# A change to a kernel

A Trainium2 kernel in Tile for eight cores. Each change is traced through the code before it is run; then its result is given, and at the end why.

## The inputs

From the reference program:

~~~python
D_MODEL = 1024
BATCH = 1
SEQ = 512
DEPTH = 2
MEM_LEN = 256
N_EVEN = (DEPTH + 1) // 2
N_ODD = DEPTH // 2
MIX_WIDTH = D_MODEL
EPS = 1e-6
Q_BLOCK = 128
HGRN_DIM = 128
HGRN_WIDTH = MIX_WIDTH // 2
HGRN_HEADS = HGRN_WIDTH // HGRN_DIM
HGRN_CHUNK = 64
DIFF_WIDTH = MIX_WIDTH - HGRN_WIDTH
DIFF_HEADS = 4
DIFF_V_DIM = DIFF_WIDTH // DIFF_HEADS
DIFF_QK_DIM = DIFF_V_DIM // 2
FOX_WIDTH = MIX_WIDTH // 2
FOX_HEADS = 8
FOX_DIM = FOX_WIDTH // FOX_HEADS
CONV_CH = MIX_WIDTH - FOX_WIDTH
CONV_WIDTH = 31
XATTN_HEADS = 4
XATTN_DIM = D_MODEL // XATTN_HEADS
D_FF = 2816
EVEN_IN = 4 * HGRN_WIDTH + 3 * DIFF_WIDTH
EVEN_SPLITS = [HGRN_WIDTH, 2 * HGRN_WIDTH, 3 * HGRN_WIDTH, 4 * HGRN_WIDTH,
               4 * HGRN_WIDTH + DIFF_WIDTH, 4 * HGRN_WIDTH + 2 * DIFF_WIDTH]
ODD_IN = 3 * FOX_WIDTH + FOX_HEADS + 2 * CONV_CH
ODD_SPLITS = [FOX_WIDTH, 2 * FOX_WIDTH, 3 * FOX_WIDTH, 3 * FOX_WIDTH + FOX_HEADS,
              3 * FOX_WIDTH + FOX_HEADS + CONV_CH]
~~~

The reference program's inputs, by name, type and shape, before any split over the cores:

~~~text
x: bfloat16 [1, 512, 1024]
mem: bfloat16 [1, 256, 1024]
ffn_norm_pre: bfloat16 [2, 2, 1024]
ffn_norm_post: bfloat16 [2, 2, 1024]
ffn_w_gate: bfloat16 [2, 2, 1024, 2816]
ffn_w_up: bfloat16 [2, 2, 1024, 2816]
ffn_w_down: bfloat16 [2, 2, 2816, 1024]
mix_norm_pre: bfloat16 [2, 1024]
mix_norm_post: bfloat16 [2, 1024]
even_w_in: bfloat16 [1, 1024, 3584]
even_w_out: bfloat16 [1, 1024, 1024]
hgrn_lb_logits: bfloat16 [1, 512]
hgrn_norm_g: bfloat16 [1, 512]
diff_lambda: bfloat16 [1, 4, 64]
diff_norm_g: bfloat16 [1, 512]
odd_w_in: bfloat16 [1, 1024, 2568]
odd_w_out: bfloat16 [1, 1024, 1024]
fox_f_bias: bfloat16 [1, 8]
conv_w: bfloat16 [1, 31, 512]
conv_b: bfloat16 [1, 512]
conv_ln_g: bfloat16 [1, 512]
conv_ln_b: bfloat16 [1, 512]
xattn_norm_pre: bfloat16 [2, 1024]
xattn_norm_post: bfloat16 [2, 1024]
mem_norm_g: bfloat16 [2, 1024]
xattn_w_q: bfloat16 [2, 1024, 1024]
xattn_w_kv: bfloat16 [2, 1024, 2048]
xattn_w_o: bfloat16 [2, 1024, 1024]
~~~

## The kernel

This version passes the check below. Parts that the changes do not touch are left out, as marked.

~~~python
import math
import numpy as np
import concourse.bass as bass
import concourse.tile as tile
from concourse import mybir
F32 = mybir.dt.float32
BF = mybir.dt.bfloat16
HF = mybir.dt.float16
ACT = mybir.ActivationFunctionType
ALU = mybir.AluOpType
AX = mybir.AxisListType
G8 = [list(range(8))]
# ... lines 13 to 42 left out
def kernel(tc, ins, outs):
    nc = tc.nc
    out = outs[0]
    V, S, P, T, Y = nc.vector, nc.scalar, nc.gpsimd, nc.tensor, nc.sync
    from contextlib import ExitStack
    es = ExitStack()
    with es:
        cst = es.enter_context(tc.tile_pool(name="cst", bufs=1))
# ... lines 51 to 57 left out
        def after(a, b, sync=False):
            cls = mybir.DependencyClass.Sync if sync else mybir.DependencyClass.NoSync
            tc.add_manual_dep(a.ins, b.ins.name, mybir.DependencyInfo(cls, mybir.DependencyReason.DATA), reason="order")
        st = {"act": None, "tab": None, "gate": None, "order": None}
        LE, SI = "natural_log_exp_and_others", "silu_and_others"
        def act_set(name):
            if st["tab"] == name:
                return
            p = S.preload_act_table_set(name)
            if st["act"] is not None:
# ... lines 68 to 70 left out
        def act(name=None, **kw):
# ... lines 72 to 75 left out
            i = S.activation(**kw)
# ... lines 77 to 80 left out
        def hot(t, n, follow):
            for k in range(n):
                i = T.matmul(t, lhsT=ident, rhs=tro[:, 0:256], start=True, stop=True)
                if k == 0:
                    after(i, follow)
        def behind(i):
            if st["order"] is not None:
                after(i, st["order"])
                st["order"] = None
        def pdma(**kw):
            i = P.dma_start(**kw)
            if st["gate"] is not None:
                after(i, st["gate"], True)
            return i
        def ydma(**kw):
            i = Y.dma_start(**kw)
            if st["gate"] is not None:
# ... lines 98 to 105 left out
        S.dma_start(out=cf[:], in_=cdram[:, :])
# ... lines 107 to 194 left out
        def rstd(sq, n, nm, bias=None, keep=None, follow=None, warm=(0, None)):
            ssp = smps(f"ss{nm}")
            hot(ssp[:, 0:256], *warm)
            for c in range(8):
                st["ss"] = T.matmul(ssp[:, 0:32 * n], lhsT=ones[:], rhs=sq[:, :, c, :], start=(c == 0), stop=(c == 7))
                if c == 0 and follow is not None:
                    after(st["ss"], follow)
# ... lines 202 to 205 left out
            kw = {} if bias is None else {"bias": bias[:]}
# ... lines 207 to 216 left out
        def post_norm(y, g, nm, half, h0=0, n=2, out=None, warm=(0, None)):
# ... lines 218 to 224 left out
            V.tensor_tensor(out=hT[:, hs] if out is None else out, in0=hT[:, hs], in1=yg[:, 0:n], op=ALU.add)
        def new_hn(nm):
            return ap.tile([128, 2, 8, 32], HF, name=f"hn{nm}", tag="hn", bufs=2)
        class Raw:
# ... lines 229 to 232 left out
            def prep(self, follow=None):
                self.hg = ap.tile([128, 2, 8, 32], F32, name=f"hgr{self.nm}", tag="ex", bufs=1)
                i = V.tensor_tensor(out=self.hg[:], in0=hT[:], in1=gb(self.g, 2), op=ALU.mult)
                if follow is not None:
                    after(i, follow)
            def start(self, h):
                st["hn"] = V.tensor_tensor(out=self.hn[:, h:h + 1], in0=hT[:, h:h + 1], in1=gb(self.g, 1), op=ALU.mult)
            def exchange(self):
# ... lines 241 to 243 left out
                return tc.collective(replica_groups=G8, shared_outs=[t[:] for t in self.ev] + [self.btc[:]], sems=4)
            def send(self, cc, h):
                self.inc = cc.remote_dma_broadcast_einops(self.ev[h][:], self.hn[:, h], remote_sem=cc.sems[h], repeat="R p c f -> S p R c f")
            def send_b(self, cc, h):
                self.inc = cc.remote_dma_broadcast_einops(self.bt[h], self.b[h], remote_sem=cc.sems[2 + h], repeat="R p f -> S p R f")
            def wait(self, cc, h):
                cc.wait_inc(cc.sems[h], self.inc, acquire=[self.ev[h][:]])
            def wait_b(self, cc, h):
                cc.wait_inc(cc.sems[2 + h], self.inc, acquire=[self.bt[h]])
# ... lines 253 to 279 left out
            def scale(self, h0=0, n=1, bias=None, follow=None):
                hs, nm = slice(h0, h0 + n), f"{self.nm}{h0}"
                sq = self.sqp.pop(h0, None) or self.square(hT[:, hs], f"sqp{nm}", n)
                self.b[h0] = rstd(sq[:, 0:n], n, f"p{nm}", bias=bias, keep=f"b{h0}", follow=follow)
                return self.b[h0]
        class Entry:
            def __init__(self, g, nm):
                self.g, self.nm, self.hn, self.ev = g, nm, new_hn(nm), [None, None]
            def half(self, h):
                pre_norm(self.g, f"{self.nm}{h}", self.hn, h, 1)
                ev = ap.tile([128, 8, 8, 32], HF, name=f"ev{self.nm}{h}", tag=f"ev{h}", bufs=1)
                with tc.collective(replica_groups=G8, shared_outs=[ev[:]], sems=1) as cc:
                    inc = cc.remote_dma_broadcast_einops(ev[:], self.hn[:, h], remote_sem=cc.sems[0], repeat="R p c f -> S p R c f")
                    cc.wait_inc(cc.sems[0], inc, acquire=[ev[:]])
# ... lines 294 to 302 left out
        def columns(ent, follow):
            bp = smps("bcp")
            row = ent.btc[:].rearrange("p r h t -> p (r h t)")
            for b in range(4):
                i = T.matmul(bp[:, b:b + 1], lhsT=row[0:1, b * 128:(b + 1) * 128], rhs=one512[0:1, 0:1], start=True, stop=True)
                if b == 0:
                    after(i, follow)
# ... lines 310 to 320 left out
        def local_mm2(w, rhs, nm, warm=(0, None)):
            st["lm"], res = None, []
            for d in range(2):
                o = mmps(f"lm{nm}{d}")
                if d == 0:
                    hot(o[:, 0:256], *warm)
# ... lines 327 to 334 left out
        def local_mm(w, rhs, nm, n=8, warm=(0, None)):
            st["lm"] = None
            o = mmps(f"lm{nm}")
            hot(o[:, 0:256], *warm)
# ... lines 339 to 345 left out
        def gu(l, j, ev, f, follow=None, warm=0):
# ... lines 347 to 349 left out
            hot(p[:, 0:256], warm, follow)
            for q, w in enumerate((wg, wu)):
                for c in range(8):
                    i = T.matmul(p[0:m, q * 256:(q + 1) * 256], lhsT=w[:, c, f * 128:f * 128 + m], rhs=ev[:, :, c, :],
                                 start=(c == 0), stop=(c == 7))
                    if q == c == 0 and follow is not None:
                        after(i, follow)
# ... lines 357 to 360 left out
        def ffn(l, j, ent, nxt, during=lambda: None, fin=None, then=None, mid=lambda: None, late=lambda: None):
# ... lines 362 to 365 left out
            for h in range(2):
                ev = ent.ev[h]
                for f in range(3):
                    m = 128 if f < 2 else 96
                    if ent.ahead is not None and h == f == 0:
# ... lines 371 to 390 left out
            for h in range(2):
                snd = ap.tile([128, 8, 8, 32], HF, name=f"snd{nm}{h}", tag=f"snd{h}", bufs=1)
                rcv = ap.tile([128, 8, 8, 32], HF, name=f"rcv{nm}{h}", tag=f"rcv{h}", bufs=1)
                for dp in range(4):
# ... lines 395 to 405 left out
                    if dp == 3:
                        ia = S.copy(out=o[:, 0], in_=src[:, 0])
                        iv = V.tensor_copy(out=o[:, 1], in_=pds[1][:].rearrange("p (d r t) -> p d r t", d=2, r=8)[:, 1])
                    elif dp % 2 == 0:
                        ia = S.copy(out=o, in_=src)
                    else:
                        iv = V.tensor_copy(out=o, in_=src)
                    if h == 1 and ia is not None:
# ... lines 414 to 418 left out
                    if h == 0 and ia is not None:
                        after(ia, st["silu"])
                    if h == 0 and iv is not None:
                        after(iv, st["hh"])
                with tc.collective(replica_groups=G8, shared_outs=[rcv[:]], sems=1) as cc:
                    inc = cc.remote_dma_broadcast_einops(rcv[:], snd[:], remote_sem=cc.sems[0], rearrange="R p S c f -> S p R c f")
                    cc.wait_inc(cc.sems[0], inc, acquire=[rcv[:]])
                rcvs.append(rcv)
            def total(h, n=0):
                yps = mmps(f"ys{nm}")
                hot(yps[:, 0:256], n, st["ss"] if h else st["dd"])
# ... lines 430 to 433 left out
            if isinstance(nxt, Raw):
                nxt.prep(st["hh"] if l == j == 0 else st["mark", 0])
                with nxt.exchange() as cc:
# ... lines 437 to 443 left out
                    nxt.scale(0, follow=st["ss"])
# ... lines 445 to 449 left out
                    if callable(then):
# ... lines 451 to 453 left out
                        nxt.scale(1, follow=nxt.ahead[2])
                    else:
                        p = gu(*then, nxt.ev[0], 0, st["ss"], 6)
                        nxt.ahead = (p, st["mk"])
                        nxt.scale(1, follow=st["gul"])
# ... lines 459 to 466 left out
            with tc.collective(replica_groups=G8, shared_outs=[o[:] for o in oas], sems=2) as cc:
# ... lines 468 to 471 left out
                for h in range(2):
                    cc.wait_inc(cc.sems[h], incs[h], acquire=[oas[h][:]])
            for k, o in enumerate(oas):
                for q in range(4):
                    w = (Y, S)[q % 2].dma_start(out=out[0].rearrange("(r h t) (q f) -> h q t r f", r=8, h=2, q=4)[k, q], in_=o[32 * q:32 * q + 32])
# ... lines 477 to 499 left out
            ln = ap.tile([128, 1], F32, name=f"lno{h}", tag="nma", bufs=4)
            act(out=ln[:], in_=co[:], func=ACT.Ln, scale=1.0 / 1024, bias=epsb[:])
            rs = ap.tile([128, 1], F32, name=f"rso{h}", tag="nma", bufs=4)
            act(out=rs[:], in_=ln[:], func=ACT.Exp, scale=-0.5, bias=lnh[:])
            return pt, rs
        def residual_tp():
            pt = mmps("ptr")
            for h in range(2):
                for c in range(8):
                    q, o = c // 2, 256 * h + (c % 2) * 128
                    i = T.matmul(pt[32 * q:32 * q + 32, o:o + 128], lhsT=st["hTh"][:, h, c, :], rhs=identh, start=True, stop=True, tile_position=(0, 32 * q))
                    if h == c == 0:
                        after(i, st["sum"])
            xT = ap.tile([128, 512], F32, name="xT", tag="rse", bufs=1)
            S.copy(out=xT[:], in_=pt[:])
            st["xT"] = xT
        def load_big(dram, nm, tag="wl", bufs=2):
            w = wp.tile([128, 8, 1024], BF, name=f"w{nm}", tag=tag, bufs=bufs)
            for h in range(4):
                ydma(out=w[:, 2 * h:2 * h + 2, :], in_=dram[256 * h:256 * h + 256].rearrange("(c p) f -> p c f", p=128))
            return w
        kvs = {}
        mem = {}
        gM = cst.tile([128, 16], BF, name="gM")
        def mem_prep():
            mt = ap.tile([128, 2, 1024], BF, name="mt", tag="arg", bufs=1)
            ydma(out=mt[:], in_=ins["mem"][0].rearrange("(b p) d -> p b d", p=128))
            VM = cst.tile([16, 128], BF, name="VM")
            ydma(out=VM[:], in_=ins["mem_norm_g"][:, :].rearrange("l (c p) -> (l c) p", p=128))
            mem["mt"], mem["VM"] = mt, VM
        def mem_norm():
            mt = mem["mt"]
            tpg = smps("tpg", (128, 16), BF)
            after(T.transpose(tpg[:], mem["VM"][:], ident[0:16, 0:16]), st["gu", 0])
            V.tensor_copy(out=gM[:], in_=tpg[:])
            ssm = cst.tile([128, 2], F32, name="ssm")
            jnk = ap.tile([128, 1024], BF, name="jnk", tag="hg", bufs=2)
            for b in range(2):
                act(out=jnk[:], in_=mt[:, b, :], func=ACT.Square, accum_out=ssm[:, b:b + 1])
            P.tensor_scalar(out=ssm[:], in0=ssm[:], scalar1=1.0 / 1024, scalar2=EPS, op0=ALU.mult, op1=ALU.add)
            P.tensor_tensor(out=ssm[:], in0=ssm[:], in1=mhalf[:], op=ALU.pow)
            mh = ap.tile([128, 2, 1024], HF, name="mh", tag="ST", bufs=1)
            for b in range(2):
                V.tensor_scalar(out=mh[:, b, :], in0=mt[:, b, :], scalar1=ssm[:, b:b + 1], scalar2=None, op0=ALU.mult)
            mem["h"] = mh
        def mem_tp():
            mem["tp"] = []
            for b in range(2):
                tp = ps.tile([128, 8, 128], HF, name="tpm", tag="mm", bufs=6)
                for c in range(8):
                    i = T.transpose(tp[:, c, :], mem["h"][:, b, c * 128:(c + 1) * 128], identh)
                    if b == c == 0:
                        after(i, st["ss"])
                mem["tp"].append(tp)
        def mem_out():
            mnT = ap.tile([128, 8, 256], HF, name="mnT", tag="mn1", bufs=1)
            for b in range(2):
                i = S.copy(out=mnT[:, :, b * 128:(b + 1) * 128], in_=mem["tp"][b][:])
                for q in st["act"]:
                    after(i, q)
            mem["n"], mem["g"] = mnT, gM
        def load_kv(l):
            w = wp.tile([128, 8, 256], BF, name=f"wkv{l}", tag="wkv", bufs=1)
            ydma(out=w[:, :, 0:128], in_=ins["xattn_w_kv"][l, :, bass.ds(pid * 128, 128)].rearrange("(c p) f -> p c f", p=128))
# ... lines 564 to 581 stand in the diff
            kv = ap.tile([128, 512], HF, name=f"kvo{l}", tag=("xq", "kvo1")[l], bufs=1)
            S.copy(out=kv[:], in_=pk[:])
            kvs["own", l] = kv
        def mem_exchange(l):
            kv = kvs["own", l]
            kva = cst.tile([128, 8, 512], HF, name=f"kva{l}")
            with tc.collective(replica_groups=G8, shared_outs=[kva[:]], sems=1) as cc:
                inc = cc.remote_dma_broadcast_einops(kva[:], kv[:], remote_sem=cc.sems[0], repeat="R p f -> S p R f")
                cc.wait_inc(cc.sems[0], inc, acquire=[kva[:]])
            kvs[l] = kva
        def xattn(l, ymix, wq, wo, ent):
            nm = f"x{l}"
            kva = kvs[l]
            q = Raw(gain("xpre", l), ggain("mx", l), nm)
            q.prep(st["pt"])
            q.join(ymix, gain("mpost", l), False, 0, 2, (3, st["le"]))
            hn = q.hn
            fol = st["ss"]
            bq = q.scale(0, 2, lns)
            ent.prep()
            qp = local_mm(wq, lambda k: hn[:, :, k, :], f"q{nm}", warm=(14, fol))
            qT = ap.tile([128, 8, 64], HF, name=f"qT{nm}", tag="xq", bufs=1)
            for c in range(0, 8, 4):
                V.tensor_tensor(out=qT[:, c:c + 4].rearrange("p c (h t) -> p h c t", h=2), in0=qp[:, :, c:c + 4],
                                in1=bq.rearrange("p (h t) -> p h t", h=2).unsqueeze(2).to_broadcast([128, 2, 4, 32]), op=ALU.mult)
            sp = mmps(f"sx{nm}")
            hot(sp[:, 0:256], 6, st["le"])
            for hd in range(4):
                hp, h2 = hd // 2, hd % 2
                for i in range(2):
                    sx = T.matmul(sp[hp * 64:hp * 64 + 64, h2 * 256:(h2 + 1) * 256], lhsT=qT[:, 2 * hd + i, :], rhs=kva[:, 2 * hd + i, 0:256],
                             start=(i == 0), stop=(i == 1))
            nmx = ap.tile([128, 2], F32, name=f"nmx{nm}", tag="nmx", bufs=1)
            for h2 in range(2):
                V.tensor_reduce(out=nmx[:, h2:h2 + 1], in_=sp[:, h2 * 256:(h2 + 1) * 256], axis=AX.X, op=ALU.max, negate=True)
            pe = ap.tile([128, 2, 256], HF, name=f"pe{nm}", tag="xpe", bufs=1)
            rsum = ap.tile([128, 2], F32, name=f"rsum{nm}", tag="xrs", bufs=1)
            for h2 in range(2):
                act(out=pe[:, h2, :], in_=sp[:, h2 * 256:(h2 + 1) * 256], func=ACT.Exp, bias=nmx[:, h2:h2 + 1], accum_out=rsum[:, h2:h2 + 1])
            for h2 in range(2):
# ... lines 622 to 628 stand in the diff
            pT = ap.tile([128, 4, 128], HF, name=f"pT{nm}", tag="xpT", bufs=1)
            V.tensor_copy(out=pT[:], in_=tp[:])
            for hd in range(4):
                hp, h2 = hd // 2, hd % 2
                for i in range(2):
                    c = 2 * hd + i
                    for sc in range(2):
                        ox = T.matmul(op[:, c * 64:(c + 1) * 64], lhsT=kva[:, c, 256 + sc * 128:256 + sc * 128 + 128],
                                 rhs=pT[:, h2 * 2 + sc, hp * 64:hp * 64 + 64], start=(sc == 0), stop=(sc == 1))
            oT = ap.tile([128, 8, 64], HF, name=f"oT{nm}", tag="xo", bufs=1)
            V.tensor_copy(out=oT[:, 0:4], in_=op[:, 0:256].rearrange("p (c t) -> p c t", c=4))
            S.copy(out=oT[:, 4:8], in_=op[:, 256:512].rearrange("p (c t) -> p c t", c=4))
            yp = local_mm(wo, lambda k: oT[:, k, :], f"o{nm}", warm=(5, ox))
            with ent.exchange() as cc:
                for h in range(2):
                    ent.join(yp[:, h:h + 1], gain("xpost", l), False, h, 1, (3, st["ss"] if h else st["le"]))
                    ent.send(cc, h)
                ent.wait(cc, 0)
                fol = st["ss"]
                ent.scale(0)
                ent.send_b(cc, 0)
                p = gu(l, 1, ent.ev[0], 0, fol, 14)
                ent.ahead = (p, st["mk"])
                ent.scale(1, follow=st["gul"])
                ent.wait(cc, 1)
                ent.wait_b(cc, 0)
                ent.send_b(cc, 1)
                ent.wait_b(cc, 1)
        def scores(qTt, kTt, nm, rows, follow=None, blocks=(3, 2, 1, 0)):
            sps = {}
            for b in blocks:
                n = (b + 1) * 128
                sps[b] = mmps(f"sa{nm}")
                i = T.matmul(sps[b][:, 0:n], lhsT=qTt[0:rows, b * 128:(b + 1) * 128], rhs=kTt[0:rows, 0:n], start=True, stop=False)
                if follow is not None:
                    after(i, follow)
                st["sc"] = T.matmul(sps[b][:, n - 128:n], lhsT=ident, rhs=negm, start=False, stop=True)
            return sps
        def attention(qTt, kTt, nm, o, vt, rows=67, bias=None, fill=lambda b: None, sps=None):
            PT = ap.tile([128, 4, 512], HF, name=f"PT{nm}", tag="PT", bufs=1)
            order = (3, 2, 1, 0)
            nms = {}
            sps = sps or scores(qTt, kTt, nm, rows)
            for b in order:
                n = (b + 1) * 128
                sp = sps[b]
                nmx = ap.tile([128, 1], F32, name=f"nma{nm}", tag="nma", bufs=4)
                if bias is None:
                    after(V.tensor_reduce(out=nmx[:], in_=sp[:, 0:n], axis=AX.X, op=ALU.max, negate=True), st["la"])
                else:
                    V.tensor_tensor_reduce(out=sp[:, 0:n], in0=sp[:, 0:n], in1=bias[:, 0:n], scale=1.0, scalar=-3.0e38,
                                           op0=ALU.add, op1=ALU.max, accum_out=nmx[:])
                    V.tensor_scalar(out=nmx[:], in0=nmx[:], scalar1=-1.0, scalar2=None, op0=ALU.mult)
                nms[b] = nmx
            fill(4)
            for b in order:
                n = (b + 1) * 128
                pe = ap.tile([128, 512], HF, name=f"pea{nm}", tag="pea", bufs=2)
                rsum = ap.tile([128, 1], F32, name=f"rsa{nm}", tag="rsa", bufs=2)
                act(out=pe[:, 0:n], in_=sps[b][:, 0:n], func=ACT.Exp, bias=nms[b][:], accum_out=rsum[:])
                V.reciprocal(out=rsum[:], in_=rsum[:])
                V.tensor_scalar(out=pe[:, 0:n], in0=pe[:, 0:n], scalar1=rsum[:], scalar2=None, op0=ALU.mult)
                fill(b)
                tp = smps(f"tpa{nm}", (128, 4, 128), HF)
# ... lines 693 to 696 left out
                for j in range(b + 1):
                    st["od"] = T.matmul(o[:, ob], lhsT=vt(j), rhs=PT[:, j, ob], start=(j == 0), stop=(j == b))
# ... lines 699 to 701 left out
        def load_even():
# ... lines 703 to 712 left out
            L["kv"] = load_kv(0)
# ... lines 714 to 726 left out
        def even_first(ent):
            pqf, pqk = mmps("pqf"), mmps("pqk")
            return ((pqf, pqk),) + even_proj(ent, 0, pqf, pqk, L["ev"])
        def even_mixer(ent, w, wo):
# ... lines 731 to 744 left out
            L["kv1"] = load_kv(1)
# ... lines 746 to 759 left out
            after(V.tensor_tensor(out=o3, in0=o3, in1=ent.bt[1], op=ALU.mult), i)
            sd = ap.tile([128, 256], F32, name="sd", tag="sd", bufs=1)
            act(out=sd[:], in_=zz[:], func=ACT.Ln, bias=1.0)
            fg = ap.tile([128, 256], F32, name="fg", tag="fg", bufs=1)
            fgi = act(out=fg[:], in_=sd[:], func=ACT.Exp, scale=-1.0)
            kh = ap.tile([128, 256], HF, name="kh", tag="hh01", bufs=1)
            khi = V.tensor_tensor(out=kh[:], in0=zz[:], in1=fg[:], op=ALU.mult)
            after(bfill(), khi)
            cs = ap.tile([128, 256], F32, name="cs", tag="yp", bufs=1)
            V.tensor_tensor_scan(out=cs[:], data0=one256[:], data1=sd[:], initial=0.0, op0=ALU.mult, op1=ALU.add)
            qd = ap.tile([128, 512], HF, name="qd", tag="qatt", bufs=1)
            tk = lambda t: t.rearrange("p (r h t) -> p r h t", r=8, h=2)
            hm = lambda t: t.rearrange("p (h r t) -> p r h t", h=2, r=8)
            after(act(out=tk(qd[0:64, :]), in_=hm(pqk[0:64, :]), func=ACT.Copy, scale=0.125), fgi)
            S.copy(out=tk(kd[0:64, :]), in_=hm(pqk[64:128, :]))
            P.memset(qd[64:67, :], 1.0)
            lv = [128, 64, 32, 16]
            arg = ap.tile([128, 4, 256], F32, name="arg", tag="arg", bufs=1)
            for li, h in enumerate(lv):
                nb = 256 // (2 * h)
                c4 = cs[:].rearrange("p (b x) -> p b x", x=2 * h)
                a4 = arg[:, li, :].rearrange("p (b x) -> p b x", x=2 * h)
                bd = c4[:, :, h - 1:h].to_broadcast([128, nb, h])
                E = V if li < 2 else P
                E.tensor_tensor(out=a4[:, :, 0:h], in0=c4[:, :, 0:h], in1=bd, op=ALU.subtract)
                E.tensor_tensor(out=a4[:, :, h:2 * h], in0=bd, in1=c4[:, :, h:2 * h], op=ALU.subtract)
            la = ap.tile([128, 256], F32, name="la", tag="fg", bufs=1)
            c16 = cs[:].rearrange("p (b x) -> p b x", x=16)
            st["la"] = V.tensor_tensor(out=la[:].rearrange("p (b x) -> p b x", x=16), in0=c16, in1=c16[:, :, 7:8].to_broadcast([128, 16, 16]), op=ALU.subtract)
            lk = ap.tile([128, 256], BF, name="lk", tag="hh10", bufs=1)
            lq = ap.tile([128, 256], BF, name="lq", tag="hh11", bufs=1)
            act(out=lk[:], in_=la[:], func=ACT.Exp)
            act(out=lq[:], in_=la[:], func=ACT.Exp, scale=-1.0)
            V.tensor_tensor(out=lk[:], in0=lk[:], in1=kh[:], op=ALU.mult)
            V.tensor_tensor(out=lq[:], in0=lq[:], in1=qh[:], op=ALU.mult)
            nce = ap.tile([128, 1], F32, name="nce")
            V.tensor_scalar(out=nce[0:64, :], in0=cs[0:64, 255:256], scalar1=-1.0, scalar2=None, op0=ALU.mult)
            kx = ap.tile([128, 256], HF, name="kx", tag="hh02", bufs=1)
            qx = ap.tile([128, 256], HF, name="qx", tag="hh12", bufs=1)
            act(out=kx[0:64, :], in_=cs[0:64, :], func=ACT.Exp, bias=nce[0:64, :])
            act(out=qx[0:64, :], in_=cs[64:128, :], func=ACT.Exp, scale=-1.0)
            st["kx"] = V.tensor_tensor(out=kx[0:64, :], in0=kx[0:64, :], in1=kh[0:64, :], op=ALU.mult)
            V.tensor_tensor(out=tok4(qx[0:64, :]), in0=tok4(qx[0:64, :]), in1=tok(pqf[0:64, :], 1), op=ALU.mult)
            vt = ap.tile([128, 4, 256], HF, name="vt", tag="vt", bufs=1)
            ST = ap.tile([128, 4, 512], HF, name="ST", tag="ST", bufs=1)
            snd = ap.tile([128, 8, 2, 64], HF, name="sndm", tag="sndm", bufs=1)
            A, B = [None, None], [None, None]
            def values(b0):
                pv = mmps("pvt")
                for b in (b0, b0 + 1):
                    for c in range(8):
                        st["od"] = T.matmul(pv[:, (b - b0) * 256:(b - b0 + 1) * 256], lhsT=evc[:, c, b * 128:(b + 1) * 128], rhs=w[:, c, 256:512],
                                            start=(c == 0), stop=(c == 7))
                        if b == b0 and c == 0:
                            after(st["od"], mk)
                pv2 = pv[:].rearrange("p (b v) -> p b v", b=2)
                for q in range(2):
                    st["vt"] = act(out=vt[:, b0 + q, :], in_=pv2[:, q], func=ACT.Copy, scale=bcol[:, b0 + q:b0 + q + 1])
            def values2():
                values(2)
                gp = smps("gp")
                for c in range(4):
                    for k in range(8):
                        i = T.matmul(gp[:, c * 64:(c + 1) * 64], lhsT=wgt[:, k, c * 128:(c + 1) * 128], rhs=hn[:, :, k, :], start=(k == 0), stop=(k == 7))
# ... lines 824 to 830 stand in the diff
                    pr = slice(64 * a, 64 * a + 64)
                    for i in range(2):
                        u = i * 128
                        T.matmul(A[a][:, u:u + 128], lhsT=lk[pr, u:u + 128], rhs=lq[pr, u:u + 128], start=True, stop=True)
                    T.matmul(A[a][:, 256:384], lhsT=kl[pr, 0, 0:128], rhs=ql[pr, 0, 128:256], start=True, stop=True)
                for j in range(2):
                    T.matmul(X[:, j * 256:(j + 1) * 256], lhsT=kx[0:64, j * 128:(j + 1) * 128], rhs=qx[0:64, :], start=True, stop=True)
                for a in range(2):
                    S.copy(out=ST[:, 2 * a, a * 256 + 128:a * 256 + 256], in_=A[a][:, 256:384])
                    S.copy(out=ST[:, a, 256:512], in_=X[:, a * 256:(a + 1) * 256])
            def levels():
                B[0], B[1] = mmps("hB0"), mmps("hB1")
                for a in range(2):
                    pr = slice(64 * a, 64 * a + 64)
                    for i in range(2):
                        u = i * 128
                        T.matmul(B[a][:, u:u + 128], lhsT=kl[pr, 1, u:u + 128], rhs=ql[pr, 1, u:u + 128], start=True, stop=False, skip_group_check=True)
                for a in range(2):
                    pr = slice(64 * a, 64 * a + 64)
                    for i in range(4):
                        u, q = 64 * i, i % 2
                        T.matmul(B[a][64 * q:64 * q + 64, u:u + 64], lhsT=kl[pr, 2, u:u + 64], rhs=ql[pr, 2, u:u + 64],
                                 start=False, stop=False, skip_group_check=True)
                for a in range(2):
                    pr = slice(64 * a, 64 * a + 64)
                    for i in range(8):
                        u, q = 32 * i, i % 4
                        T.matmul(B[a][32 * q:32 * q + 32, u:u + 32], lhsT=kl[pr, 3, u:u + 32], rhs=ql[pr, 3, u:u + 32],
                                 start=False, stop=(i == 7), skip_group_check=True, tile_position=(64 * a, 32 * q))
                for j in range(4):
                    a, u = j // 2, (j % 2) * 128
                    V.tensor_copy(out=ST[:, j, j * 128:(j + 1) * 128], in_=B[a][:, u:u + 128])
                    V.copy_predicated(out=ST[:, j, j * 128:(j + 1) * 128], mask=leafm[:], data=A[a][:, u:u + 128])
            values(0)
            ex = ap.tile([128, 4, 256], HF, name="ex", tag="ex", bufs=1)
            for d in range(2):
                j = act(out=ex[:, 2 * d:2 * d + 2], in_=arg[:, 2 * d:2 * d + 2], func=ACT.Exp)
                after(j, st["vt"])
            for li, h in enumerate(lv):
                def hv(t, s, h=h):
                    return t.rearrange("p (b x) -> p b x", x=2 * h)[:, :, s * h:(s + 1) * h]
                E = V if li < 2 else P
                E.tensor_tensor(out=hv(kl[:, li, :], 0), in0=hv(kh[:], 0), in1=hv(ex[:, li, :], 0), op=ALU.mult)
                i = E.tensor_tensor(out=hv(ql[:, li, :], 1), in0=hv(qh[:], 1), in1=hv(ex[:, li, :], 1), op=ALU.mult)
            L["kv1"] = fold(1, L["kv1"], i)
            work = {4: values2, 3: lambda: None, 2: leaves, 1: levels, 0: lambda: None}
            od = mmps("od")
            attention(qd, kd, nm, od, lambda j: vt[:, j, 128:256], fill=lambda b: work[b]())
            for h in range(2):
                g4 = GG[:, 0:4, 32 * h:32 * h + 32]
                after(V.tensor_tensor(out=g4, in0=g4, in1=ent.b[h].unsqueeze(1).to_broadcast([128, 4, 32]), op=ALU.mult), st["pt"])
            silu_ps(GG[:, 0:4, :], GG[:, 0:4, :], "gg", [128, 4, 64], 0, st["pt"])
            V.tensor_tensor(out=GG[:, 0:4, :], in0=GG[:, 0:4, :], in1=bc(gB[:, 16:20], 64), op=ALU.mult)
            S.copy(out=snd[:, :, 1, :], in_=od[:].rearrange("p (r t) -> p r t", r=8))
            oh = mmps("oh")
            apply_v(oh, lambda j: vt[:, j, 0:128], ST)
# ... lines 887 to 899 stand in the diff
            sq = ap.tile([128, 8, 64], BF, name="sqe", tag="sq", bufs=2)
            rse = ap.tile([128, 512], F32, name="rse", tag="rse", bufs=1)
            V.tensor_tensor(out=yy[:, 0:4, :], in0=r5[:, :, 0, 0, :], in1=r5[:, :, 1, 0, :], op=ALU.add)
            V.scalar_tensor_tensor(out=yy[:, 4:8, :], in0=r5[:, :, 1, 1, :], scalar=nlam[:], in1=r5[:, :, 0, 1, :], op0=ALU.mult, op1=ALU.add)
            for q in range(2):
                cq, fq = slice(4 * q, 4 * q + 4), slice(256 * q, 256 * q + 256)
                act(out=sq[:, cq], in_=yy[:, cq], func=ACT.Square)
                V.tensor_tensor(out=yy[:, cq], in0=yy[:, cq], in1=GG[:, cq], op=ALU.mult)
                sse = smps("sse")
                if q == 0:
                    hot(sse[:, 0:256], 12, st["kv"])
                st["sse"] = T.matmul(sse[:, 0:256], lhsT=ones[:], rhs=sq[:, cq], start=True, stop=True)
                act(out=rse[:, fq], in_=sse[:, 0:256], func=ACT.Ln, scale=1.0 / 128, bias=epsb[:])
                act(out=rse[:, fq], in_=rse[:, fq], func=ACT.Exp, scale=-0.5)
                V.tensor_tensor(out=yb[:, cq], in0=yy[:, cq], in1=rse[:, fq].rearrange("p (c t) -> p c t", c=4), op=ALU.mult)
            yp = local_mm2(wo, lambda k: yb[:, k, :], "woe", warm=(10, st["sse"]))
            return mk, yp
        def silu_ps(o, x, nm, shape, p0, follow):
            e = ap.tile([128] + shape[1:], F32, name=f"se{nm}", tag="se", bufs=1)
            sl = e[p0:p0 + shape[0]]
            after(V.tensor_scalar(out=sl, in0=x, scalar1=-40.0, scalar2=None, op0=ALU.max), follow)
            act(out=sl, in_=sl, func=ACT.Exp, scale=-1.0)
            act(out=sl, in_=sl, func=ACT.Ln, bias=1.0)
            act(out=sl, in_=sl, func=ACT.Exp, scale=-1.0)
            V.tensor_tensor(out=o, in0=x, in1=sl, op=ALU.mult)
        def load_odd():
            w = wp.tile([128, 8, 321], BF, name="wod", tag="wmix", bufs=1)
            src = ins["odd_w_in"][0]
            def ld(o, n, off):
                ydma(out=w[:, :, o:o + n], in_=src[:, bass.ds(off, n)].rearrange("(c p) f -> p c f", p=128))
            ld(0, 64, pid * 64)
            ld(64, 64, pid * 64 + 512)
            ld(128, 64, pid * 64 + 1544)
            ld(192, 64, pid * 64 + 2056)
            ld(256, 64, pid * 64 + 1024)
            with nc.allow_non_contiguous_dma("one column"):
                ld(320, 1, pid + 1536)
            return w
        def odd_proj(ent, h, o, lo, w):
            a = None
            for c in range(8):
                b = T.matmul(o, lhsT=w[:, c, lo:lo + 128], rhs=ent.ev[h][:, :, c, :], start=(c == 0), stop=(c == 7))
                a = a or b
            return a, b
        def odd_first(ent):
            pag, pqk = smps("pag0"), mmps("pqk1")
            a, _ = odd_proj(ent, 0, pag[:, 0:256], 128, L["od"][0])
            _, b = odd_proj(ent, 0, pqk[:, 0:256], 0, L["od"][0])
            return (pag, pqk), a, b
        def odd_mixer(ent, w, wo):
            nm = "od"
            ev = ent.ev
            evc = tok_contig(ev)
            (pag0, pqk), _, _ = ent.ahead
            pv = mmps("pvt1")
            pag = [pag0, smps("pag1")]
            qo = ap.tile([128, 512], BF, name="qo", tag="qatt", bufs=1)
            ko = ap.tile([128, 512], BF, name="ko", tag="sd", bufs=1)
            se = ap.tile([128, 2, 256], F32, name="seo", tag="ST", bufs=1)
            def halves(t, h):
                return t.rearrange("p (r h t) -> p h r t", r=8, h=2)[:, h]
            def qk(h):
                o3 = pqk[:, h * 256:(h + 1) * 256].rearrange("p (r t) -> p r t", r=8)
                V.scalar_tensor_tensor(out=halves(qo[0:64, :], h), in0=o3[0:64], scalar=0.125, in1=ent.bt[h][0:64], op0=ALU.mult, op1=ALU.mult)
# ... lines 964 to 969 left out
            def gated(h, lead, tail):
# ... lines 971 to 978 left out
                if tail is not None:
# ... lines 980 to 997 left out
            L["wq1"] = load_big(ins["xattn_w_q"][1], "wq1")
# ... lines 999 to 1019 left out
            hot(pFs[0][:, 0:256], 6, st["sc"])
# ... lines 1021 to 1027 left out
            for d in range(2):
                S.copy(out=Fr[:, 256 * d:256 * d + 256], in_=pFs[d][:, 0:256])
# ... lines 1030 to 1047 left out
            st["sent"] = S.copy(out=snd[0:64, :, :], in_=oo[0:64, :].rearrange("p (r t) -> p r t", r=8))
            rcv = ap.tile([128, 8, 64], HF, name="rcvo", tag="rcvm", bufs=1)
            with tc.collective(replica_groups=G8, shared_outs=[rcv[:]], sems=1) as cc:
                inc = cc.remote_dma_broadcast_einops(rcv[:], snd[:], remote_sem=cc.sems[0], rearrange="R p S f -> S p R f")
                cc.wait_inc(cc.sems[0], inc, acquire=[rcv[:]])
# ... lines 1053 to 1056 left out
            hot(mup[:, 0:256], 9, st["od"])
# ... lines 1058 to 1077 left out
                V.tensor_tensor(out=xc[C, cs_], in0=xc[C, cs_], in1=bc(gB[C, 32 + 4 * q:36 + 4 * q], 64), op=ALU.add)
                act(out=rcv[C, cs_], in_=xc[C, cs_], func=ACT.Silu)
            act_set(LE)
            yp = local_mm2(wo, lambda k: rcv[:, k, :], "woo", warm=(18, st["sse"]))
            return mk, yp
        def output(cc, h, ys, oas, incs):
            pt, rs = ys
            ot = ap.tile([128, 256], BF, name="ot", tag="pea", bufs=2)
            i = V.scalar_tensor_tensor(out=ot[:], in0=pt[:, 0:256], scalar=rs[:, 0:1], in1=st["xT"][:, 256 * h:256 * h + 256], op0=ALU.mult, op1=ALU.add)
            st["ot"] = i
            incs.append(cc.remote_dma_broadcast_einops(oas[h][:], ot[:], remote_sem=cc.sems[h], repeat="R p f -> S p R f"))
        one512 = cst.tile([128, 512], F32, name="one512")
        P.memset(one512[:], 1.0)
        one256 = one512[:, 0:256]
        kl = cst.tile([128, 4, 256], HF, name="kl")
        ql = cst.tile([128, 4, 256], HF, name="ql")
        P.memset(kl[:], 0.0)
        P.memset(ql[:], 0.0)
        U = cst.tile([128, 544], HF, name="U")
        P.memset(U[:], 0.0)
        e00 = Raw(gain("fpre", 0, 0), None, "f00")
        with e00.exchange() as cc:
            for h in range(2):
                e00.start(h)
                e00.send(cc, h)
            for h in range(2):
                e00.scale(h)
                e00.send_b(cc, h)
                e00.wait(cc, h)
            for h in range(2):
                e00.wait_b(cc, h)
        eev = Raw(gain("mpre", 0), ggain("fm", 0), "ev")
        L = {}
        GG = cst.tile([128, 8, 64], F32, name="GG")
        lpb = cst.tile([128, 4, 64], BF, name="lpb")
        fbb = cst.tile([128, 1], BF, name="fbb")
        alf = ap.tile([128, 512], F32, name="alf", tag="se", bufs=1)
        gB = cst.tile([128, 128], F32, name="gB")
        kd = cst.tile([128, 512], HF, name="kd")
        fb = cst.tile([128, 1], F32, name="fb")
        lpr = cst.tile([128, 2, 64], F32, name="lpr")
        lps = cst.tile([128, 2], F32, name="lps")
        nlam = cst.tile([128, 1], F32, name="nlam")
        dg = cst.tile([128, 16, 64], BF, name="dg")
        def mid00():
            st["gate"] = st["mark", 0]
            mem_prep()
            st["gate"] = None
            mem_norm()
        def during00():
            st["gate"] = st["mark", 0]
            load_gains()
            pdma(out=VB[16:20, :], in_=ins["hgrn_norm_g"][0].rearrange("(c p) -> c p", p=128))
            pdma(out=VB[20:24, :], in_=ins["diff_norm_g"][0].rearrange("(c p) -> c p", p=128))
            pdma(out=VB[24:32, 64:128], in_=ins["conv_ln_g"][0].rearrange("(c p) -> c p", p=64))
            pdma(out=VB[32:40, 64:128], in_=ins["conv_ln_b"][0].rearrange("(c p) -> c p", p=64))
            for hh in range(2):
                pdma(out=VB[40:41, 64 * hh:64 * hh + 64], in_=ins["conv_b"][:, bass.ds(ppid * 64, 64)])
            for hh in range(2):
                pdma(out=VB[41:72, 64 * hh:64 * hh + 64], in_=ins["conv_w"][0, :, bass.ds(ppid * 64, 64)])
            pdma(out=lpb[:], in_=ins["diff_lambda"][0].partition_broadcast(128))
            pdma(out=fbb[:], in_=ins["fox_f_bias"][:, bass.ds(ppid, 1)].to_broadcast([128, 1]))
            pdma(out=alf[64:67, :], in_=adram[bass.ds(ppid, 1)].rearrange("a r s -> (a r) s"))
            load_down(0, 0, ffw[0, 0][2])
# ... lines 1142 to 1149 stand in the diff
        after(V.tensor_copy(out=gB[:], in_=tpb[:]), st["hT"])
        V.tensor_scalar(out=GG[:, 4:8, :], in0=bc(gB[:, 20:24], 64), scalar1=0.8, scalar2=None, op0=ALU.mult)
        after(V.tensor_copy(out=kd[64:67, :], in_=alf[64:67, :]), st["dd"])
        after(V.tensor_copy(out=fb[:], in_=fbb[:]), st["dd"])
        i = V.tensor_tensor(out=lpr[:], in0=lpb[:, 0::2, :], in1=lpb[:, 1::2, :], op=ALU.mult)
        after(i, st["dd"])
        V.tensor_reduce(out=lps[:], in_=lpr[:], axis=AX.X, op=ALU.add)
        wev = L["ev"]
        act(out=lps[:], in_=lps[:], func=ACT.Exp)
        V.tensor_tensor(out=nlam[:], in0=lps[:, 1:2], in1=lps[:, 0:1], op=ALU.subtract)
        lam_init = 0.8 - 0.6 * math.exp(0.0)
        V.tensor_scalar(out=nlam[:], in0=nlam[:], scalar1=-lam_init, scalar2=None, op0=ALU.add)
        mk, yp = even_mixer(eev, wev, lambda: load_big(ins["even_w_out"][0], "woe"))
        st["gate"] = st["sent"]
        wq0 = load_big(ins["xattn_w_q"][0], "wq0")
        wo0 = load_big(ins["xattn_w_o"][0], "wo0")
        st["gate"] = st["le"]
        ffw[0, 1] = load_ffn(0, 1)
        st["gate"] = None
        e01 = Raw(gain("fpre", 0, 1), ggain("xf", 0), "f01")
        xattn(0, yp, wq0, wo0, e01)
        e10 = Raw(gain("fpre", 1, 0), ggain("ff"), "f10")
        def during01():
            mem_exchange(1)
            st["gate"] = st["mark", 0]
            ffw[1, 0] = load_ffn(1, 0)
            st["gate"] = None
            for hh in range(2):
                pr = slice(64 * hh, 64 * hh + 64)
                wv = gB[pr, 41 + hh:41 + hh + 32].rearrange("p (k two) -> p k two", two=2)[:, :, 0:1]
                i = P.tensor_tensor(out=dg[pr], in0=wv.to_broadcast([64, 16, 64]), in1=i2[pr, :].unsqueeze(1).to_broadcast([64, 16, 64]), op=ALU.mult)
                after(i, st["mark", 1], True)
        ffn(0, 1, e01, e10, during01, then=(1, 0))
        eod = Raw(gain("mpre", 1), ggain("fm", 1), "od")
        def during10():
            st["gate"] = st["mark", 0]
            L["od"] = load_odd(), load_woo()
            st["gate"] = None
        def load_woo():
            woo = wp.tile([128, 8, 1024], BF, name="woo", tag="wl", bufs=2)
            for hh in range(2):
                for q in range(2):
                    ydma(out=woo[64 * hh:64 * hh + 64, 4 * q:4 * q + 4, :],
                         in_=ins["odd_w_out"][0, 512 * hh + 256 * q:512 * hh + 256 * q + 256].rearrange("(c p) f -> p c f", p=64))
            return woo
        ffn(1, 0, e10, eod, during10, then=odd_first)
        wod, woo = L["od"]
        mk, yp = odd_mixer(eod, wod, woo)
        st["gate"] = st["sent"]
        ffw[1, 1] = load_ffn(1, 1)
        wo1 = load_big(ins["xattn_w_o"][1], "wo1")
        st["gate"] = None
        e11 = Raw(gain("fpre", 1, 1), ggain("xf", 1), "f11")
        xattn(1, yp, L["wq1"], wo1, e11)
        hTh = ap.tile([128, 2, 8, 32], HF, name="hTh", tag="ex", bufs=1)
        P.tensor_copy(out=hTh[:], in_=hT[:])
        st["hTh"] = hTh
        own32 = ap.tile([128, 32], F32, name="own32", tag="xpT", bufs=1)
        P.tensor_tensor(out=own32[:], in0=ident[:, 0:32], in1=ident[:, 32:64], op=ALU.add)
        for q in (2, 3):
            P.tensor_tensor(out=own32[:], in0=own32[:], in1=ident[:, 32 * q:32 * q + 32], op=ALU.add)
        ffn(1, 1, e11, output)
~~~

## The check

Each version is built for the chip and then run in the instruction-level simulator with its race detector on. The run must end, and the outputs must be finite and agree with the reference within bounds. A version can fail by a data race, a semaphore race, a deadlock, NaN or inf, wrong values, a read of memory that it has not written, or a refusal by the build. The simulator fills memory that was never written with NaN and refuses most reads of bytes that still belong to an earlier tile. Tile gives a tile its slot at its first write; tiles of one tag take their slots in the order in which the code first writes them, while other ready work may be reordered; a deadlock over slots is found when the kernel is built. The race detector takes semaphore waits and drains, with what follows from them, as order. Queue order serves between TensorE's matmuls and transposes, except in the row-tile case below; on another engine it does not order a compute instruction's write after an earlier compute instruction's read, whatever the distance. It also counts as data races, when nothing orders them, two engines on one PSUM bank and 32-partition quadrant, reads included; two matmuls from different row tiles of one tiling mode into one bank and quadrant; and two Pool instructions in which different Q7 cores both read or both write the same 16 partitions, the cores being counted from each operand's start partition. A wait on an engine's compute instruction covers its earlier compute instructions. Most reads of SBUF or PSUM bytes last written under another tensor's name are refused, padding included.

## Change 1, to the kernel above

~~~diff
--- before.py
+++ after.py
@@ -564,18 +564,18 @@
             ydma(out=w[:, :, 128:256], in_=ins["xattn_w_kv"][l, :, bass.ds(pid * 128 + 1024, 128)].rearrange("(c p) f -> p c f", p=128))
             return w
         def fold(l, w, follow=None):
-            wf = ap.tile([128, 8, 256], HF, name=f"wkf{l}", tag=("ST", "snd0")[l], bufs=1)
+            wf = ap.tile([128, 8, 256], HF, name=f"wkf{l}", tag=("snd1", "snd0")[l], bufs=1)
             i = P.tensor_tensor(out=wf[:], in0=w[:], in1=bc(gM[:, l * 8:l * 8 + 8], 256), op=ALU.mult)
             if follow is not None:
                 after(i, follow)
             return wf
-        def mem_kv(l, w):
+        def mem_kv(l, w, follow=None):
             mnT = mem["n"]
             pk = mmps("pk")
             for c in range(8):
                 i = T.matmul(pk[:, 0:256], lhsT=w[:, c, 0:128], rhs=mnT[:, c, :], start=(c == 0), stop=(c == 7))
                 if c == 0:
-                    after(i, st["od"])
+                    after(i, st["od"] if follow is None else follow)
             for b in range(2):
                 for c in range(8):
                     st["kv"] = T.matmul(pk[:, 256 + b * 128:384 + b * 128], lhsT=mnT[:, c, b * 128:(b + 1) * 128], rhs=w[:, c, 128:256], start=(c == 0), stop=(c == 7))
@@ -622,7 +622,10 @@
                 V.reciprocal(out=rsum[:, h2:h2 + 1], in_=rsum[:, h2:h2 + 1])
                 V.tensor_scalar(out=pe[:, h2, :], in0=pe[:, h2, :], scalar1=rsum[:, h2:h2 + 1], scalar2=None, op0=ALU.mult)
             op = mmps(f"ox{nm}")
-            hot(op[:, 0:256], 14, sx)
+            if l == 0:
+                mem_kv(1, L["kv1"], sx)
+            else:
+                hot(op[:, 0:256], 14, sx)
             tp = smps(f"tpx{nm}", (128, 4, 128), HF)
             for q in range(4):
                 T.transpose(tp[:, q, :], pe[:, q // 2, (q % 2) * 128:(q % 2) * 128 + 128], identh)
@@ -824,7 +827,6 @@
                         if c == k == 0:
                             after(i, st["od"])
                 S.copy(out=GG[:, 0:4, :], in_=gp[:, 0:256].rearrange("p (c t) -> p c t", c=4))
-                mem_kv(0, L["kv"])
             def leaves():
                 A[0], A[1], X = mmps("hA0"), mmps("hA1"), mmps("hX")
                 for a in range(2):
@@ -887,13 +889,13 @@
             st["sent"] = V.tensor_copy(out=snd[:, :, 0, :], in_=oh[:].rearrange("p (r t) -> p r t", r=8))
             rcv = ap.tile([128, 8, 2, 64], HF, name="rcvm", tag="rcvm", bufs=1)
             kva = cst.tile([128, 8, 512], HF, name="kva0")
+            mem_kv(0, L["kv"])
             with tc.collective(replica_groups=G8, shared_outs=[rcv[:], kva[:]], sems=2) as cc:
-                ik = cc.remote_dma_broadcast_einops(kva[:], kvs["own", 0][:], remote_sem=cc.sems[1], repeat="R p f -> S p R f")
                 inc = cc.remote_dma_broadcast_einops(rcv[:], snd[:], remote_sem=cc.sems[0], rearrange="R p S c f -> S p R c f")
                 cc.wait_inc(cc.sems[0], inc, acquire=[rcv[:]])
+                ik = cc.remote_dma_broadcast_einops(kva[:], kvs["own", 0][:], remote_sem=cc.sems[1], repeat="R p f -> S p R f")
                 cc.wait_inc(cc.sems[1], ik, acquire=[kva[:]])
             kvs[0] = kva
-            mem_kv(1, L["kv1"])
             r5 = rcv[:].rearrange("p (h m) c t -> p h m c t", m=2)
             yy = ap.tile([128, 8, 64], F32, name="yy", tag="yy", bufs=1)
             yb = ap.tile([128, 8, 64], HF, name="yb", tag="yb", bufs=1)
@@ -1142,8 +1144,8 @@
             L["ev"] = load_even()
             st["gate"] = None
             gains()
-            L["kv"] = fold(0, L["kv"])
         ffn(0, 0, e00, eev, during00, mid=mid00, late=mem_tp, then=even_first)
+        L["kv"] = fold(0, L["kv"])
         mem_out()
         tpb = smps("tpb", (128, 128), BF)
         after(T.transpose(tpb[:], VB[:], ident), st["dd"])
~~~

### Trace

1. The diff, in order.
 - `fold`: `wkf0` moves from tag `ST` to tag `snd1`. `wkf1` stays in `snd0`.
 - `mem_kv`: gains `follow`; its first matmul is placed after `follow` or, without one, after `st["od"]`.
 - `xattn`: for l == 0, `mem_kv(1, L["kv1"], sx)` replaces 14 filler matmuls on `op`.
 - `values2`: `mem_kv(0, ...)` is removed.
 - `even_mixer` tail: `mem_kv(0, ...)` stands before the collective, the `kva` send follows the wait for `rcv`, and `mem_kv(1)` is removed.
 - Top level: `fold(0, ...)` moves from `during00` to after `ffn(0, 0, ...)`.

2. Size of `wkf0` in its new slot. `[128, 8, 256]` HF is 8*256*2 = 4096 bytes per partition. The ffn tile `snd{nm}1`, `[128, 8, 8, 32]` HF, is also 8*8*32*2 = 4096. The `ST` tile, `[128, 4, 512]` HF, is 4096 as well, so no tag grows and no sum is needed.

3. Can `wkf0` get `snd1` without a cycle? The previous holder is `snd` with h = 1 in `ffn(0, 0)`, fully written over dp 0..3 and read by `cc.remote_dma_broadcast_einops(rcv[:], snd[:], ...)`. With `fold(0)` now after the `ffn` call, the first writes in code order are snd1 of ffn(0,0), `wkf0`, snd1 of ffn(0,1). Had `fold(0)` stayed in `during00`, its place relative to the h = 1 write would matter; it has left. The release depends on the send that reads the slot, and nothing in that send needs `wkf0`. The same kind of reuse happens at `wkf1`, which takes `snd0` after the h = 0 send. No cycle appears.

4. Who supplies the fold's inputs? `L["kv"] = load_kv(0)` in `load_even` writes both column halves, 0:128 and 128:256. `gM` is written whole by `V.tensor_copy(out=gM[:], in_=tpg[:])` in `mem_norm`, run through `mid00` inside the ffn. Both precede the moved fold in program order, so Tile adds the waits. The Pool instruction has SBUF operands over 128 partitions from partition 0, so its cores keep to their own partitions.

5. Tag `wkv` has bufs=1. `L["kv1"] = load_kv(1)` in `even_mixer` overwrites the raw weights, and its slot is freed by `fold(0)`. The fold now comes later but still before `even_mixer` is called. The chain is h = 1 send, fold(0), load_kv(1), fold(1); it runs forward only. `L["kv"]` is rebound to the folded tile before `mem_kv(0, L["kv"])`, so no gain factor is missed. `even_first` uses only `L["ev"]`.

6. Does `wkf0` live long enough? It is now read after `oh`, well past `leaves`, where `ST` is first written. In tag `ST` that would be a wait of `ST` on a matmul which comes after `apply_v(oh, ..., ST)`, a cycle. The move to `snd1` takes it out of that chain. The order in `ST` is `mh`, then the `ST` tile; `mh` is freed by the eight transposes per block in `mem_tp`. The next printed `snd1` write is in `ffn(0, 1)`, after the mixer. Lines 731 to 744 and 746 to 759 are left out and could hold another user; none is printed.

7. PSUM of the mixer. Removing `pk` from `values2` lowers demand on the six `mm` banks during attention: `sps` take four, `pvt` one. At the new place `od` has its reader `S.copy(out=snd[:, :, 1, :], ...)` and `oh` has `st["sent"]`; both readers precede `pk` and do not depend on it. `pk` therefore gets a bank. Its columns are 0:256 for K, then 256:384 and 384:512 for V, 512 fp32 in all, exactly one bank. The groups run one after another, so a `start` that clears the bank's bits does not hit an open sum; the Trainium skill's PSUM page says such a start clears bits and leaves data. `S.copy` reads after the last matmul through a tracked dependency.

8. `kvo0` in tag `xq`: it is written by `S.copy(out=kv[:], in_=pk[:])` before the collective, so `kvs["own", 0]` exists when named. The next printed user is `qT` of `xattn(0)`, which waits for the send's read. That send does not need `qT`.

9. Can the reordered collective confuse its semaphores? Now `sems[0]` carries snd to rcv and is waited; then `sems[1]` carries kv to kva and is waited. Each semaphore has one kind of increment and one wait. A fast peer may send its `kva` part while this core still waits on `sems[0]`; that raises `sems[1]` alone and writes a buffer in `shared_outs` since the start, not used earlier. Every core issues the snd broadcast before any wait, so all first waits can be met, then all second sends go out. A send after a wait within one collective also stands in `ent.wait(cc, 0)` followed by `ent.send_b(cc, 0)`. No circular wait results.

10. `hot(sse[:, 0:256], 12, st["kv"])` now follows the last matmul of `mem_kv(0)`, already traced when the line runs. An order edge to an earlier TensorE instruction is forward. The filler lands in a region later overwritten by a `start=True` matmul.

11. `mem_kv(1)` in `xattn(0)`. `sx` is the last score matmul, hd = 3, i = 1, earlier on the same engine. The `mm` sequence is `sp`, `pk`, then `op` at its first `ox` matmul. At most `qp`, `sp`, `pk` and `op` are held here, 4 of 6 banks even if `qp` were late. `pk` is released by a ScalarE copy that waits on nothing later.

12. `op` for l = 0 has lost its filler write: is anything read unwritten? For c = 0..7 the matmuls write `op[:, c*64:(c+1)*64]`, covering 0:512, each group starting at sc = 0 and ending at sc = 1. The filler was never an input. `oT` reads 0:256 and 256:512, all written.

13. Lifetimes of the inputs of `mem_kv(1)`: `wkf1` holds `snd0`, whose next printed first write is in `ffn(0, 1)`, after `xattn(0)`. `mnT` holds `mn1`; the printed lines give that tag no second user, though the body of `join`, which runs before this point, is left out. `kvo1` has its own tag and is written before `mem_exchange(1)` in `during01` reads it. `kvs["own", 1]` is therefore present.

14. Does the extra ScalarE copy in `xattn(0)` disturb the softmax? It reads `pk` and writes `kvo1`; `pe`, `rsum` and `nmx` are other tiles. It needs no table switch and goes through `S.copy`, outside `act`.

15. Weighing: the riskiest new access is the late read of `wkf0` in `snd1`; it closes because the next printed holder is in `ffn(0, 1)` and `ST` no longer depends on it. The stretched life of `mnT` rests on tag `mn1` having no other printed user. Semaphores, banks and values close. The forecast is a pass, with a small remainder for a slot cycle through unprinted tags.

Verdict before the run: it passes the check (chance of passing: 83 in 100).

### Result

The version passed the check.

## Why change 1 passed

A near version deadlocked:

~~~text
concourse.bass_interp.DeadlockException: Deadlock detected!
Tile ST_777 (needed by I-917, InstTensorCopy from kernel.py::841) is waiting for a slot of tag 'ST' (without tag= or offset=, a tile's tag is its name) of pool 'ap' (bufs=1); all of that tag's slots are held by wkf0_436.
If the tiles on a line above must be live at the same time, raise bufs= for their tag or give some of them another tag.
Core 0, ins I-920, InstTensorCopy from kernel.py::842 deadlocked waiting for instruction I-918, InstTensorCopy from kernel.py::842 to start in instruction I-920
[cut]
~~~

From that version to this one:

~~~diff
--- before.py
+++ after.py
@@ -565,5 +565,5 @@
             return w
         def fold(l, w, follow=None):
-            wf = ap.tile([128, 8, 256], HF, name=f"wkf{l}", tag=("ST", "snd0")[l], bufs=1)
+            wf = ap.tile([128, 8, 256], HF, name=f"wkf{l}", tag=("snd1", "snd0")[l], bufs=1)
             i = P.tensor_tensor(out=wf[:], in0=w[:], in1=bc(gM[:, l * 8:l * 8 + 8], 256), op=ALU.mult)
             if follow is not None:
@@ -1145,6 +1145,6 @@
             st["gate"] = None
             gains()
-            L["kv"] = fold(0, L["kv"])
         ffn(0, 0, e00, eev, during00, mid=mid00, late=mem_tp, then=even_first)
+        L["kv"] = fold(0, L["kv"])
         mem_out()
         tpb = smps("tpb", (128, 128), BF)
~~~

The easiest place to break was the slot of `wkf0`. `mem_kv(0, L["kv"])` now reads it only after `apply_v(oh, lambda j: vt[:, j, 0:128], ST)` has begun to read the `ST` tile. With `wkf0` in the one slot of tag `ST`, `leaves` cannot write `S.copy(out=ST[:, 2 * a, ...])` until the slot is freed. The freeing matmuls follow the tile that waits. The near version's message says this: `ST_777` waits for tag `ST`, "held by wkf0_436". The copy it names is likely the first one in `leaves`.

`tag=("snd1", "snd0")[l]` takes `wkf0` out of that chain. The moved `L["kv"] = fold(0, L["kv"])` then puts its first write after the h = 1 `snd` of `ffn(0, 0)`. So `wkf0` waits only for that send. The next printed holder is the h = 1 `snd` of `ffn(0, 1)`, after `mem_kv(0)`. With the new tag but the fold left in `during00`, `wkf0` would probably take `snd1` before `ffn(0, 0)` needed it; the call site of `during` is left out, and this was not run.

The deciding rule comes from the stated check and the message: a slot is taken at first write and freed only after the last access.

On a chip. No chip run of this version is shown, and a pass in the simulator leaves that open.

The trace in hindsight. The forecast was right; step 6, with step 3, decided it and described the cycle that the near version then met. Step 9 is false where it says "while this core still waits on `sems[0]`" and "so all first waits can be met, then all second sends go out". By default `cc.wait_inc` executes nothing and holds no engine; later accesses to `rcv` wait. The `kva` send is not held by the first wait, and the two semaphores still keep the counts apart. Steps 6 and 13 leaned on left-out lines for other users of `snd1` and `mn1`. The pass settles those doubts for this build, as well as the bank count of steps 7 and 11.

To carry over. When a consumer of a bufs=1 tile is moved later, check that no tile of the same tag must be first written and read before that consumer, and that the producer's first write falls in the right place among the new tag's holders.
